# Hybrid block of gated recurrence, causal convolution and MLP, 1024 tokens

A Trainium2 kernel in Tile, and a series of changes to it. Each change is traced through the code, then its result is given.

The kernel normalises 16 meta rows and 1024 token rows, projects them through split high and low weight parts, runs a gated recurrence and a 31-tap convolution side by side, and finishes with an output projection and an MLP, in two halves of 512 tokens. Apart from a few constants set directly, every step is first recorded by `Plan.add` as an op on one of five engines, with predecessors found mainly from overlapping column ranges of the buffers it reads and writes. `forward` then simulates the ops and gives each tagged `Buf` one of a fixed number of places per tag, holding back up to `KEEP` places for buffers whose makers come earlier. `issue` creates the tiles in order of simulated start and calls each op's function, which builds the real instruction. Matmul and transpose results go to the PSUM tags `mm` and `tr`, the running convolution sums to `cv`, and some transposes and the warm-up matmuls to `cv` as well.

## The inputs

The reference program's inputs, by name, type and shape:

~~~text
x: float32 [1, 1024, 1024]
meta_tokens: float32 [16, 1024]
norm_mix_g: float32 [1, 1024]
w_in: float32 [1, 1024, 2048]
lru_conv_w: float32 [1, 4, 512]
lru_conv_b: float32 [1, 512]
lru_gate_a_w: float32 [1, 8, 64, 64]
lru_gate_a_b: float32 [1, 512]
lru_gate_x_w: float32 [1, 8, 64, 64]
lru_gate_x_b: float32 [1, 512]
lru_a_param: float32 [1, 512]
cc_conv_w: float32 [1, 31, 512]
cc_conv_b: float32 [1, 512]
cc_ln_g: float32 [1, 512]
cc_ln_b: float32 [1, 512]
out_norm_lru_g: float32 [1, 512]
out_norm_cc_g: float32 [1, 512]
w_out: float32 [1, 1024, 1024]
norm_mlp_g: float32 [1, 1024]
w_mlp_up: float32 [1, 1024, 4096]
w_mlp_down: float32 [1, 4096, 1024]
norm_final_g: float32 [1024]
~~~

## The kernel

This version passes the check below.

~~~python
import bisect
import heapq
from contextlib import ExitStack
import concourse.bass as bass
import concourse.tile as tile
from concourse import mybir
from concourse.masks import make_identity
from concourse._compat import with_exitstack
F32 = mybir.dt.float32
F32R = mybir.dt.float32r
BF16 = mybir.dt.bfloat16
I32 = mybir.dt.int32
AF = mybir.ActivationFunctionType
ALU = mybir.AluOpType
PSUM = bass.MemoryType.PSUM
P = 128
D = 1024
KD = D // P
META = 16
SEQ = 1024
T = META + SEQ
TA = META + 512
DC = 512
NCT = DC // P
CW = 31
LW = 4
DFF = 4096
NF = DFF // P
NG = NF // 2
EPS = 1e-6
A1 = (0, 272)
A2 = (272, 528)
A1X = (META, 272)
B0 = (528, 1040)
PIECES = (A1, A2, B0)
(R_CB, R_GA, R_GX, R_AP, R_CCB, R_LNG, R_LNB, R_ONL, R_ONC) = range(9)
R_LW = 9
R_CW = R_LW + LW
NPAR = R_CW + CW
PER = {1: 4, 2: 4}
STAT = ("dve", "act", "act", "act")
NWARM = 70
START = 0.7
SLOT = 532
BUFS = {"s": 54, "w": 16, "c": NCT, "ty": 22, "mm": 4, "tr": 2, "cv": 2}
PSUM_TAGS = ("mm", "tr", "cv")
KEEP = {"s": 10, "w": 8, "c": 4, "ty": 6, "mm": 3, "tr": 1, "cv": 2}
SHAPES = {"s": SLOT, "w": 1024, "c": 30 + T, "ty": 16, "mm": 512, "tr": 512, "cv": 512}
TABLES = {AF.Sigmoid: 1, AF.Tanh: 2, AF.Exp: 3, AF.Sqrt: 4, AF.Gelu_apprx_tanh: 5, AF.Silu: 6}
G_FIN = 8
G_OUT = 12
class Buf:
    def __init__(self, plan, tag, dt):
        self.plan, self.tag, self.dt = plan, tag, dt
        self.real = None
        self.uses = 0
        self.log = []
    def __getitem__(self, key):
        rows, cols = key
        lo = cols.start or 0
        hi = SHAPES.get(self.tag, 4096) if cols.stop is None else cols.stop
        return Ref(self, lo, hi, rows)
class Ref:
    def __init__(self, buf, lo, hi, rows=slice(None), post=None):
        self.buf, self.lo, self.hi, self.rows, self.post = buf, lo, hi, rows, post
    def ap(self):
        a = self.buf.real[self.rows, self.lo:self.hi]
        return self.post(a) if self.post else a
    def view(self, fn):
        old = self.post
        return Ref(self.buf, self.lo, self.hi, self.rows,
                   fn if old is None else lambda a: fn(old(a)))
    def __getitem__(self, key):
        rows, cols = key
        lo = self.lo + (cols.start or 0)
        hi = self.hi if cols.stop is None else self.lo + cols.stop
        return Ref(self.buf, lo, hi, self.rows if rows == slice(None) else rows, self.post)
    @property
    def f32(self):
        return self.view(lambda a: a.bitcast(F32))
class Op:
    __slots__ = ("eng", "dur", "fn", "bufs", "prio", "seq", "preds", "succs", "table", "nbytes", "lat")
    def latency(self, s):
        if s.eng == self.eng and not self.nbytes:
            return 0.13 if self.eng in ("dve", "pool", "sp") else 0.0
        return self.lat
class Plan:
    def __init__(self, nc, pools):
        self.nc, self.pools = nc, pools
        self.ops = []
        self.offset = 0
        self.fences = []
    def buf(self, tag, dt=F32):
        return Buf(self, tag, dt)
    def fixed(self, real):
        b = Buf(self, None, None)
        b.real = real
        return b
    def add(self, eng, dur, fn, reads, writes, table=None, nbytes=0, after=()):
        op = Op()
        op.eng, op.dur, op.fn, op.table, op.nbytes = eng, dur, fn, table, nbytes
        op.seq = len(self.ops)
        op.prio = op.seq + self.offset
        op.succs = []
        op.lat = 0.9 if nbytes else 0.15
        preds = {o.seq: o for o in after}
        for refs, wr in ((reads, False), (writes, True)):
            for r in refs:
                bank = r.buf.tag in PSUM_TAGS
                for lo, hi, w, o in r.buf.log:
                    if (wr or w) and lo < r.hi and r.lo < hi or bank and o.eng != eng:
                        preds[o.seq] = o
        for refs, wr in ((reads, False), (writes, True)):
            for r in refs:
                if wr:
                    r.buf.log = [e for e in r.buf.log if not (r.lo <= e[0] and e[1] <= r.hi)]
                r.buf.log.append((r.lo, r.hi, wr, op))
        preds.pop(op.seq, None)
        op.preds = list(preds.values())
        for o in op.preds:
            o.succs.append(op)
        op.bufs = list({id(r.buf): r.buf for r in list(reads) + list(writes)
                        if r.buf.tag is not None}.values())
        for b in op.bufs:
            b.uses += 1
        self.ops.append(op)
        return op
    def forward(self, prio):
        ops = self.ops
        free = {k: list(range(n)) for k, n in BUFS.items()}
        left = {}
        todo = {k: [] for k in BUFS}
        held = set()
        maker = {}
        for o in ops:
            for b in o.bufs:
                left[b] = b.uses
                k = (o.seq, o.seq)
                if b not in maker or maker[b] > k:
                    maker[b] = k
        for b, k in maker.items():
            todo[b.tag].append(k)
        for v in todo.values():
            v.sort()
        engs = ("pe", "act", "dve", "pool", "sp")
        wait = {e: [] for e in engs}
        busy = {e: 0.0 for e in engs}
        table = None
        dma_free = 0.0
        events = []
        npred = [len(o.preds) for o in ops]
        ready = [0.0] * len(ops)
        start = [0.0] * len(ops)
        for o in ops:
            if not o.preds:
                heapq.heappush(events, (START, 0, o.seq, "ready"))
        t = 0.0
        done = 0
        while done < len(ops):
            if not events:
                stuck = sorted(i for e in engs for i in wait[e])[:12]
                raise RuntimeError(f"no buffers left: {free} "
                                   f"{[(ops[i[1]].eng, i) for i in stuck]}")
            t = events[0][0]
            while events and events[0][0] <= t + 1e-9:
                _, _, k, what = heapq.heappop(events)
                if what == "ready":
                    heapq.heappush(wait[ops[k].eng], (prio[k], k))
                elif what == "end":
                    for b in ops[k].bufs:
                        left[b] -= 1
                        if left[b] == 0:
                            free[b.tag].append(b.place)
            for e in engs:
                if busy[e] > t + 1e-9:
                    continue
                skipped = []
                while wait[e]:
                    item = heapq.heappop(wait[e])
                    o = ops[item[1]]
                    new = [b for b in o.bufs if b not in held]
                    need = {}
                    for b in new:
                        need[b.tag] = need.get(b.tag, 0) + 1
                    if any(len(free[b.tag]) - need[b.tag]
                           < min(KEEP[b.tag], bisect.bisect_left(todo[b.tag], maker[b]))
                           for b in new):
                        skipped.append(item)
                        continue
                    for b in new:
                        held.add(b)
                        b.place = free[b.tag].pop(0)
                        todo[b.tag].remove(maker[b])
                    dur = o.dur
                    if o.table is not None and o.table != table:
                        dur += 1.28
                        table = o.table
                    start[o.seq] = t
                    busy[e] = end = t + dur
                    if o.nbytes:
                        dma_free = end = max(dma_free, end + 0.65) + o.nbytes / 360e3
                    done += 1
                    heapq.heappush(events, (busy[e], 2, o.seq, "free"))
                    heapq.heappush(events, (end + o.lat, 1, o.seq, "end"))
                    for s in o.succs:
                        npred[s.seq] -= 1
                        ready[s.seq] = max(ready[s.seq], end + o.latency(s))
                        if npred[s.seq] == 0:
                            heapq.heappush(events, (ready[s.seq], 0, s.seq, "ready"))
                    break
                for item in skipped:
                    heapq.heappush(wait[e], item)
        self.length = t
        return start
    def schedule(self):
        start = self.forward([o.prio for o in self.ops])
        return sorted(self.ops, key=lambda o: (start[o.seq], o.seq))
    def issue(self):
        n = 0
        for o in self.schedule():
            for b in o.bufs:
                if b.real is None:
                    n += 1
                    b.real = self.pools[b.tag].tile([P, SHAPES[b.tag]], b.dt, name=f"{b.tag}_{n}",
                                                    tag=f"{b.tag}{b.place}", bufs=1)
            o.fn()
def width(r):
    return r.hi - r.lo
@with_exitstack
def hymba_kernel(
    ctx: ExitStack,
    tc: tile.TileContext,
    x, meta, norm_mix_g, w_in, lru_conv_w, lru_conv_b, gate_a_w, gate_a_b,
    gate_x_w, gate_x_b, a_param, cc_conv_w, cc_conv_b, cc_ln_g, cc_ln_b,
    on_lru_g, on_cc_g, w_out, norm_mlp_g, w_up, w_down, norm_final_g,
    out,
):
    nc = tc.nc
    const = ctx.enter_context(tc.tile_pool(name="const", bufs=1))
    sb = ctx.enter_context(tc.tile_pool(name="sb", bufs=1))
    ps = ctx.enter_context(tc.tile_pool(name="ps", bufs=1, space=PSUM))
    pools = {k: (ps if k in PSUM_TAGS else sb) for k in BUFS}
    pl = Plan(nc, pools)
    def refs(*a):
        return [r for r in a if isinstance(r, Ref)]
    def val(v):
        return v.ap() if isinstance(v, Ref) else v
    def in_psum(r):
        return r.buf.tag in PSUM_TAGS
    def act(o, i, func, scale=1.0, bias=None, accum=None):
        n = width(i)
        dur = 0.01 + 0.000916 * n + (0.0 if func == AF.Copy else 0.042)
        dur += 0.09 * len(refs(bias, accum)) + 0.115 * len(refs(scale))
        def fn():
            kw = {}
            if bias is not None:
                kw["bias"] = val(bias)
            if accum is not None:
                kw["accum_out"] = val(accum)
            if func == AF.Copy and not isinstance(scale, Ref):
                nc.scalar.copy(val(o), val(i))
            else:
                nc.scalar.activation(out=val(o), in_=val(i), func=func, scale=val(scale), **kw)
        return pl.add("act", dur, fn, refs(i, scale, bias), refs(o, accum), TABLES.get(func))
    def tt(o, a, b, op, eng="dve"):
        n = width(o)
        e = nc.vector if eng == "dve" else nc.gpsimd
        dur = 0.069 + 0.001042 * n if eng == "dve" else 0.16 + 0.0021 * n
        return pl.add(eng, dur, lambda: e.tensor_tensor(out=val(o), in0=val(a), in1=val(b), op=op),
                      refs(a, b), [o])
    def stt(o, a, s, b, op0, op1):
        dur = 0.07 + 0.06 * isinstance(s, Ref) + 0.001042 * width(o)
        return pl.add("dve", dur, lambda: nc.vector.scalar_tensor_tensor(
            out=val(o), in0=val(a), scalar=val(s), in1=val(b), op0=op0, op1=op1),
            refs(a, s, b), [o])
    def ts(o, a, s1, op0, s2=None, op1=None, after=()):
        dur = 0.07 + 0.06 * len(refs(s1, s2)) + (0.001042 if in_psum(a) or in_psum(o) else 0.00052) * width(o)
        def fn():
            kw = {} if op1 is None else {"op1": op1}
            nc.vector.tensor_scalar(out=val(o), in0=val(a), scalar1=val(s1), scalar2=val(s2),
                                    op0=op0, **kw)
        return pl.add("dve", dur, fn, refs(a, s1, s2), [o], after=after)
    def vcopy(o, i):
        return pl.add("dve", 0.07 + 0.00104 * width(o),
                      lambda: nc.vector.tensor_copy(val(o), val(i)), [i], [o])
    def vset(o, v):
        return pl.add("dve", 0.05, lambda: nc.vector.memset(val(o), v), [], [o])
    def recip(o, i):
        return pl.add("dve", 0.1, lambda: nc.vector.reciprocal(out=val(o), in_=val(i)), [i], [o])
    def scan(o, a, b, init):
        return pl.add("dve", 0.13 + 0.00104 * width(o), lambda: nc.vector.tensor_tensor_scan(
            out=val(o), data0=val(a), data1=val(b), initial=val(init),
            op0=ALU.mult, op1=ALU.add), refs(a, b, init), [o])
    def bn(mv, srcs):
        st = tiny(6 * len(srcs))
        for n, i in enumerate(srcs):
            o = st[:, 6 * n:6 * n + 6]
            pl.add("dve", 0.6, lambda o=o, i=i: nc.vector.bn_stats(out=val(o), in_=val(i)), [i], [o])
        pl.add("dve", 0.08, lambda: nc.vector.bn_aggr(out=val(mv), in_=val(st)), [st], [mv])
    def mms(o, pairs, start=True, stop=True):
        n = width(o)
        dur = len(pairs) * (0.0025 + max(n, 256) / 2400.0)
        last = len(pairs) - 1
        def fn():
            for k, (a, b) in enumerate(pairs):
                nc.tensor.matmul(val(o), val(a), val(b), start=start and k == 0,
                                 stop=stop and k == last)
        rd = [r for p in pairs for r in p]
        return pl.add("pe", dur, fn, rd, [o])
    def trs(items):
        dur = 0.11 * len(items)
        def fn():
            for o, i, rows in items:
                nc.tensor.transpose(val(o), val(i), ident.real[:rows, :rows])
        return pl.add("pe", dur, fn, [i for _, i, _ in items] + [ident[:, 0:P]],
                      [o for o, _, _ in items])
    def dma(o, src, nbytes, q="sp", after=()):
        e = nc.sync if q == "sp" else nc.gpsimd
        return pl.add(q, 0.47 if q == "sp" else 1.02, lambda: e.dma_start(val(o), src), [], [o],
                      nbytes=nbytes, after=after)
    def store(dst, i, nbytes):
        return pl.add("sp", 0.47, lambda: nc.sync.dma_start(dst, val(i)), [i], [], nbytes=nbytes)
    def slot(dt=F32, w=512):
        return pl.buf("s", dt)[:, 0:w]
    def tiny(w):
        return pl.buf("ty")[:, 0:w]
    def bank(tag):
        return pl.buf(tag)[:, 0:512]
    class prio:
        def __init__(self, off):
            self.off = off
        def __enter__(self):
            pl.offset += self.off
        def __exit__(self, *a):
            pl.offset -= self.off
    BG = 200000
    def cfix(shape, dt, name):
        return pl.fixed(const.tile(shape, dt, name=name))
    ident = cfix([P, P], F32, "ident")
    make_identity(nc, ident.real)
    ones2 = cfix([P, 2], F32R, "ones2")
    epst = cfix([P, 1], F32, "epst")
    warm = cfix([P, 1], F32, "warm")
    junk = cfix([P, 512], BF16, "junk")
    gT = cfix([P, 16], F32, "gT")
    prm = cfix([P, NCT * NPAR], F32, "prm")
    sp8 = cfix([P, NCT], F32, "sp8")
    nsp8 = cfix([P, NCT], F32, "nsp8")
    carry = cfix([P, NCT * 4], F32, "carry")
    nc.gpsimd.memset(epst.real, EPS)
    nc.gpsimd.memset(warm.real, 1.0)
    for h in range(2):
        nc.vector.tensor_copy(ones2.real[:, h:h + 1], warm.real)
    act(warm[:, 0:1], epst[:, 0:1], AF.Sqrt)
    def pc_(ct, r):
        return prm[:, ct * NPAR + r:ct * NPAR + r + 1]
    def newton(y, t, v):
        tt(t, y, y, ALU.mult)
        stt(t, t, -0.5, v, ALU.mult, ALU.mult)
        stt(y, t, 1.5, y, ALU.add, ALU.mult)
    def rsqrt_(v, n):
        y, t = tiny(n), tiny(n)
        ts(y.view(lambda a: a.bitcast(I32)), v.view(lambda a: a.bitcast(I32)), -0.5, ALU.mult,
           1597463007.0, ALU.add)
        for _ in range(3):
            newton(y, t, v)
        return y
    def rstd_of(ss, n, cnt):
        v = tiny(n)
        ts(v, ss, 1.0 / cnt, ALU.mult, EPS, ALU.add)
        return rsqrt_(v, n)
    def rstd_fast(ss, n, cnt):
        v, y, t = tiny(n), tiny(n), tiny(n)
        act(y, ss, AF.Sqrt, scale=1.0 / cnt, bias=epst[:, 0:1])
        ts(v, ss, 1.0 / cnt, ALU.mult, EPS, ALU.add)
        recip(y, y)
        newton(y, t, v)
        return y
    def scaled_splits(items):
        for hi, lo, src, g in items:
            act(hi, src, AF.Copy, scale=g)
        for hi, lo, src, g in items:
            stt(lo, src, g, hi.f32, ALU.mult, ALU.subtract)
    def split(hi, lo, src, eng="dve"):
        act(hi, src, AF.Copy)
        tt(lo, src, hi.f32, ALU.subtract, eng)
    def scaled_split(hi, lo, src, g):
        act(hi, src, AF.Copy, scale=g)
        stt(lo, src, g, hi.f32, ALU.mult, ALU.subtract)
    xf = x.rearrange("b s d -> (b s) d")
    of = out.rearrange("b s d -> (b s) d")
    w_in2 = w_in.rearrange("l d n -> (l d) n")
    def load_x(rows, src):
        t = []
        for h in range(2):
            s = slot()
            dma(s[0:rows, :], src[:, h * 512:(h + 1) * 512], rows * 2048)
            t.append(s)
        return t
    def wtile(dt=F32R):
        return pl.buf("w", dt)[:, 0:1024]
    k4 = lambda a: a.rearrange("p (k n) -> p k n", k=4)
    def load_cols(w, col):
        raws = []
        for h in range(2):
            r = wtile(F32)
            dma(r.view(k4), w[h * 512:(h + 1) * 512, col:col + 256].rearrange("(k p) n -> p k n", p=P),
                1 << 19)
            raws.append(r)
        return raws
    def load_win(col):
        return load_cols(w_in2, col)
    def split_w(src, eng="dve"):
        hi, lo = wtile(), wtile()
        act(hi, src, AF.Copy)
        tt(lo, src, hi.f32, ALU.subtract, eng)
        return hi, lo
    def prep_win(raws, eng="dve"):
        ws = [split_w(r, eng) for r in raws]
        return [[tuple(x[:, (k % 4) * 256 + j * P:(k % 4) * 256 + (j + 1) * P] for x in ws[k // 4])
                 for k in range(KD)] for j in range(2)]
    xt = [None] * 8
    gtmp = slot(w=256)
    xmeta = load_x(META, meta)
    xt[0] = load_x(P, xf[0:P])
    dma(gtmp[0:8, 0:128], norm_mix_g.rearrange("l (k p) -> (l k) p", p=P), 4096, "pool")
    dma(gtmp[0:8, 128:256], norm_mlp_g.rearrange("l (k p) -> (l k) p", p=P), 4096, "pool")
    xt[1] = load_x(P, xf[P:2 * P])
    raw_g = [load_win(1536)]
    xt[2] = load_x(P, xf[2 * P:3 * P])
    xt[3] = load_x(P, xf[3 * P:4 * P])
    raw_v = [load_win(1024)]
    for i in range(4, 8):
        xt[i] = load_x(P, xf[i * P:(i + 1) * P])
    raw_g.append(load_win(1536 + 256))
    par = slot()
    for v, r in ((lru_conv_b, R_CB), (gate_a_b, R_GA), (gate_x_b, R_GX), (a_param, R_AP),
                 (cc_conv_b, R_CCB), (cc_ln_g, R_LNG), (cc_ln_b, R_LNB), (on_lru_g, R_ONL),
                 (on_cc_g, R_ONC)):
        dma(par[r:r + 1, :], v, 2048, "pool")
    dma(par[R_LW:R_LW + LW, :], lru_conv_w.rearrange("l k c -> (l k) c"), 8192, "pool")
    dma(par[R_CW:R_CW + CW, :], cc_conv_w.rearrange("l k c -> (l k) c"), 65536, "pool")
    cbuf = [pl.buf("c") for _ in range(NCT)]
    for c in cbuf:
        pl.add("pool", 0.06, lambda c=c: nc.gpsimd.memset(val(c[:, 0:30]), 0.0), [], [c[:, 0:30]])
    tp = bank("tr")
    trs([(tp[:, 0:8], gtmp[0:8, 0:128], 8), (tp[:, 8:16], gtmp[0:8, 128:256], 8)])
    vcopy(gT[:, 0:16], tp[:, 0:16])
    wsrc = cfix([P, 256], BF16, "wsrc")
    pl.add("dve", 0.2, lambda: nc.vector.memset(wsrc.real, 1.0), [], [wsrc[:, 0:256]])
    wout = pl.buf("cv")[:, 0:256]
    with prio(BG):
        for _ in range(NWARM):
            pl.add("pe", 0.15, lambda: nc.tensor.matmul(
                val(wout), wsrc.real[:, 0:P], wsrc.real, start=True, stop=True),
                [wsrc[:, 0:256]], [wout])
    uT = {}
    def norm_rows(tiles, rf, stats="act"):
        n = len(tiles)
        ms = tiny(n)
        if any(r < P for _, r in tiles):
            vset(ms, 1.0)
        for i, (t, rows) in enumerate(tiles):
            m = ms[0:rows, i:i + 1]
            if rows == P and stats == "dve":
                mv = tiny(2)
                bn(mv, t)
                stt(m, mv[:, 0:1], mv[:, 0:1], mv[:, 1:2], ALU.mult, ALU.add)
            elif rows == P and stats == "mix":
                mv, a2 = tiny(2), tiny(1)
                act(junk[:, 0:512], t[0], AF.Square, scale=1.0 / 32.0, accum=a2)
                bn(mv, t[1:])
                stt(m, mv[:, 0:1], mv[:, 0:1], mv[:, 1:2], ALU.mult, ALU.add)
                stt(m, m, 0.5, a2, ALU.mult, ALU.add)
            else:
                a2 = tiny(2)
                for h in range(2):
                    act(junk[0:rows, 0:512], t[h][0:rows, :], AF.Square, scale=1.0 / 32.0,
                        accum=a2[0:rows, h:h + 1])
                tt(m, a2[0:rows, 0:1], a2[0:rows, 1:2], ALU.add)
        r = rf(ms, n, 1)
        for h in range(2):
            for i, (t, rows) in enumerate(tiles):
                ts(t[h][0:rows, :], t[h][0:rows, :], r[0:rows, i:i + 1], ALU.mult)
    def to_uT(tiles, half, off):
        ncols = sum(r for _, r in tiles)
        per = 512 // ncols
        for k0 in range(0, KD, per):
            b = bank("tr" if (k0 // per) % 2 else "cv")
            items = []
            col = 0
            for k in range(k0, k0 + per):
                for t, rows in tiles:
                    items.append((b[:, col:col + rows],
                                  t[k // 4][0:rows, (k % 4) * P:(k % 4 + 1) * P], rows))
                    col += rows
            trs(items)
            sp = []
            for k in range(k0, k0 + per):
                if (k, half) not in uT:
                    w = TA if half == 0 else 512
                    uT[(k, half)] = (slot(F32R, w), slot(F32R, w))
                hi, lo = uT[(k, half)]
                sp.append((hi[:, off:off + ncols], lo[:, off:off + ncols],
                           b[:, (k - k0) * ncols:(k - k0 + 1) * ncols], gT[:, k:k + 1]))
            scaled_splits(sp)
    def proj(w, piece, fine=False):
        half = 0 if piece[0] < TA else 1
        base = 0 if half == 0 else TA
        n = piece[1] - piece[0]
        o = piece[0] - base
        b = bank("mm")[:, 0:n]
        pairs = []
        for k in range(KD):
            hi, lo = uT[(k, half)]
            pk = [(w[k][0], hi[:, o:o + n]), (w[k][0], lo[:, o:o + n]),
                  (w[k][1], hi[:, o:o + n])]
            if fine:
                mms(b, pk, start=k == 0, stop=k == KD - 1)
            pairs += pk
        if not fine:
            mms(b, pairs)
        return b
    def g_evac(b, ct, piece):
        with prio(-400):
            act(cbuf[ct][:, 30 + piece[0]:30 + piece[1]], b, AF.Sigmoid)
    def v_evac(b, ct, piece):
        cs = cbuf[ct][:, 30 + piece[0]:30 + piece[1]]
        with prio(-400):
            tt(cs, b, cs, ALU.mult)
    X = [(t, P) for t in xt]
    norm_rows([(xmeta, META), X[0]], rstd_fast, STAT[0])
    norm_rows([X[1]], rstd_fast, STAT[1])
    to_uT([(xmeta, META), X[0], X[1]], 0, 0)
    wg = prep_win(raw_g[0], "pool")
    for ct in range(2):
        g_evac(proj(wg[ct], A1, True), ct, A1)
    norm_rows([X[2], X[3]], rstd_fast, STAT[2])
    to_uT([X[2], X[3]], 0, 272)
    for ct in range(2):
        g_evac(proj(wg[ct], A2, True), ct, A2)
    wv = prep_win(raw_v[0], "pool")
    norm_rows([X[4], X[5]], rstd_of, STAT[3])
    to_uT([X[4], X[5]], 1, 0)
    norm_rows([X[6], X[7]], rstd_of, STAT[3])
    to_uT([X[6], X[7]], 1, 256)
    for ct in range(2):
        for pc in (A1, A2):
            v_evac(proj(wv[ct], pc), ct, pc)
    tp = bank("tr")
    trs([(tp[:, ct * NPAR:(ct + 1) * NPAR], par[0:NPAR, ct * P:(ct + 1) * P], NPAR)
         for ct in range(NCT)])
    vcopy(prm[:, 0:NCT * NPAR], tp[:, 0:NCT * NPAR])
    gw = {}
    for name, src in (("a", gate_a_w), ("x", gate_x_w)):
        rw = slot()
        pl.add("pool", 0.3, lambda rw=rw: nc.gpsimd.memset(val(rw), 0.0), [], [rw])
        for o in range(2):
            dma(rw[o * 64:(o + 1) * 64, :].view(
                lambda a, o=o: a.rearrange("p (c n) -> p c n", c=NCT)[:, :, o * 64:(o + 1) * 64]),
                src.rearrange("l (c o) i j -> (l o) i c j", o=2)[o], 65536, "pool")
        hi = cfix([P, 512], F32R, f"gw_{name}_hi")[:, 0:512]
        lo = cfix([P, 512], F32R, f"gw_{name}_lo")[:, 0:512]
        split(hi, lo, rw)
        gw[name] = (hi, lo)
    ap_, na, ab, ex, dn, zz, z2, po = (tiny(NCT) for _ in range(8))
    vcopy(ap_, prm[:, 0:NCT * NPAR].view(
        lambda a: a.rearrange("p (c r) -> p c r", c=NCT)[:, :, R_AP]))
    ts(na, ap_, -1.0, ALU.mult)
    tt(ab, ap_, na, ALU.min)
    act(ex, ab, AF.Exp)
    ts(dn, ex, 2.0, ALU.add)
    recip(dn, dn)
    tt(zz, ex, dn, ALU.mult)
    tt(z2, zz, zz, ALU.mult)
    vset(po, 2.0 / 17.0)
    for n in (15, 13, 11, 9, 7, 5, 3, 1):
        tt(po, po, z2, ALU.mult)
        ts(po, po, 2.0 / n, ALU.add)
    tt(po, po, zz, ALU.mult)
    stt(po, na, 0.0, po, ALU.max, ALU.add)
    ts(sp8[:, 0:NCT], po, 8.0, ALU.mult)
    ts(nsp8[:, 0:NCT], po, -8.0, ALU.mult)
    def conv_pair(cts, half, after=()):
        off = META if half == 0 else TA
        acc = {ct: bank("cv") for ct in cts}
        for k in range(CW - 1, -1, -1):
            for ct in cts:
                src = cbuf[ct][:, off + k:off + k + 512]
                w = pc_(ct, R_CW + k)
                if k == CW - 1:
                    ts(acc[ct], src, w, ALU.mult, pc_(ct, R_CCB), ALU.add, after)
                else:
                    stt(acc[ct] if k else src, src, w, acc[ct], ALU.mult, ALU.add)
    def sumsq_rstd(sq):
        hi, lo = slot(F32R), slot(F32R)
        split(hi, lo, sq)
        b = bank("tr")
        for t in range(4):
            ts_ = slice(t * P, (t + 1) * P)
            mms(b[:, 2 * t:2 * t + 2], [(hi[:, ts_], ones2[:, 0:2]), (lo[:, ts_], ones2[:, 0:2])])
        return rstd_of(b[:, 0:8].view(lambda a: a.rearrange("p (t two) -> p t two", two=2)[:, :, 0]),
                       4, DC)
    def add_square(sq, y, first):
        if first:
            act(sq, y, AF.Square)
        else:
            t = slot()
            act(t, y, AF.Square)
            tt(sq, sq, t, ALU.add, "pool")
    def cc_finish(half):
        off = META if half == 0 else TA
        zs = []
        mv = tiny(8)
        for t in range(4):
            b = bank("tr")
            trs([(b[:, ct * P:(ct + 1) * P], cbuf[ct][:, off + t * P:off + (t + 1) * P], P)
                 for ct in range(NCT)])
            z = slot() if half == 0 else cbuf[t][:, 0:512]
            act(z, b, AF.Copy)
            bn(mv[:, 2 * t:2 * t + 2], [z])
            zs.append(z)
        v = tiny(4)
        ts(v, mv.view(lambda a: a.rearrange("p (t two) -> p t two", two=2)[:, :, 1]), EPS, ALU.add)
        r = rsqrt_(v, 4)
        for t in range(4):
            ts(zs[t], zs[t], mv[:, 2 * t:2 * t + 1], ALU.subtract, r[:, t:t + 1], ALU.mult)
        sq = slot()
        ys = []
        for ct in range(NCT):
            b = bank("tr")
            trs([(b[:, t * P:(t + 1) * P], zs[t][:, ct * P:(ct + 1) * P], P) for t in range(4)])
            y = cbuf[ct][:, off:off + 512]
            act(y, b, AF.Silu, scale=pc_(ct, R_LNG), bias=pc_(ct, R_LNB))
            add_square(sq, y, ct == 0)
            hi, lo = slot(F32R), slot(F32R)
            scaled_split(hi, lo, y, pc_(ct, R_ONC))
            ys.append((hi, lo))
        return ys, sumsq_rstd(sq)
    def xl_evac(ct, half, banks):
        n = TA if half == 0 else 512
        xl = slot(F32, 3 + n)
        cr = carry[:, ct * 4:ct * 4 + 3]
        if half == 0:
            vset(xl[:, 0:3], 0.0)
        else:
            vcopy(xl[:, 0:3], cr)
        col = 3
        with prio(-4000):
            for b in banks:
                act(xl[:, col:col + width(b)], b, AF.Copy)
                col += width(b)
        if half == 0:
            vcopy(cr, xl[:, n:n + 3])
        return xl
    def lru_front(ct, half, xl, st):
        n = TA if half == 0 else 512
        acc = slot(F32, n)
        ts(acc, xl[:, 3:3 + n], pc_(ct, R_LW + 3), ALU.mult, pc_(ct, R_CB), ALU.add)
        xc = xl[:, 0:n]
        for k in (2, 1, 0):
            stt(acc if k else xc, xl[:, k:k + n], pc_(ct, R_LW + k), acc, ALU.mult, ALU.add)
        hi, lo = slot(F32R, n), slot(F32R, n)
        split(hi, lo, xc)
        for name, row in (("a", R_GA), ("x", R_GX)):
            wh, wl = gw[name]
            cs = slice(ct * P, (ct + 1) * P)
            o = slot(F32, n)
            for p0, p1 in (((0, 272), (272, 528)) if half == 0 else ((0, 512),)):
                b = bank("tr" if half == 0 else "mm")[:, 0:p1 - p0]
                mms(b, [(wh[:, cs], hi[:, p0:p1]), (wl[:, cs], hi[:, p0:p1]),
                        (wh[:, cs], lo[:, p0:p1])])
                st["sig"] = act(o[:, p0:p1], b, AF.Sigmoid, bias=pc_(ct, row))
            st[name] = o
        st["xc"] = xc
    def lru_scan(cts, half, st, after=()):
        n = TA if half == 0 else 512
        sig = [st[ct]["sig"] for ct in cts] + list(after)
        prev = []
        for ct in cts:
            d = st[ct]
            d["th"] = slot(F32, n)
            prev.append(act_after(sig, d["th"], d["a"], AF.Tanh, sp8[:, ct:ct + 1]))
            tt(d["x"], d["x"], d["xc"], ALU.mult, "pool")
        nxt = []
        for ct in cts:
            d = st[ct]
            nxt.append(act_after(prev, d["a"], d["a"], AF.Exp, nsp8[:, ct:ct + 1]))
            act(d["xc"], d["a"], AF.Square)
            stt(d["th"], d["xc"], 1.0, d["th"], ALU.add, ALU.mult)
        fin = []
        for ct in cts:
            d = st[ct]
            fin.append(act_after(nxt, d["th"], d["th"], AF.Sqrt, 1.0))
            tt(d["x"], d["x"], d["th"], ALU.mult)
            cr = carry[:, ct * 4 + 3:ct * 4 + 4]
            scan(d["xc"], d["a"], d["x"], 0.0 if half == 0 else cr)
            if half == 0:
                vcopy(cr, d["xc"][:, n - 1:n])
                d["h"] = d["xc"][:, META:TA]
            else:
                d["h"] = d["xc"]
        return fin
    def act_after(after, o, i, func, scale):
        op = act(o, i, func, scale=scale)
        for a in after:
            if a not in op.preds:
                op.preds.append(a)
                a.succs.append(op)
        return op
    def gl_evac(banks):
        ge = slot()
        col = 0
        with prio(-4000):
            for b in banks:
                act(ge[:, col:col + width(b)], b, AF.Copy)
                col += width(b)
        return ge
    def lru_y(ct, h, sq):
        add_square(sq, h, ct == 0)
        hi, lo = slot(F32R), slot(F32R)
        scaled_split(hi, lo, h, pc_(ct, R_ONL))
        return hi, lo
    with prio(BG):
        conv_pair((0, 1), 0)
    for ct in range(2):
        g_evac(proj(wg[ct], B0), ct, B0)
    for ct in range(2):
        v_evac(proj(wv[ct], B0), ct, B0)
    raw_v.append(load_win(1024 + 256))
    for j, w in enumerate(prep_win(raw_g[1], "pool")):
        for pc in PIECES:
            g_evac(proj(w, pc), 2 + j, pc)
    for j, w in enumerate(prep_win(raw_v[1], "pool")):
        for pc in PIECES:
            v_evac(proj(w, pc), 2 + j, pc)
    with prio(BG):
        conv_pair((2, 3), 0)
    st = [dict() for _ in range(NCT)]
    for ct in range(NCT):
        if ct % 2 == 0:
            ws = prep_win(load_win(ct * P), "pool")
        w = ws[ct % 2]
        xl = xl_evac(ct, 0, [proj(w, A1), proj(w, A2)])
        lru_front(ct, 0, xl, st[ct])
    fin = lru_scan(range(NCT), 0, st)
    sqA = slot()
    geA = []
    for ct in range(NCT):
        if ct % 2 == 0:
            ws = prep_win(load_win(512 + ct * P), "pool")
        w = ws[ct % 2]
        geA.append(gl_evac([proj(w, A1X), proj(w, A2)]))
    for ct in range(NCT):
        act_after(fin, geA[ct], geA[ct], AF.Gelu_apprx_tanh, 1.0)
        tt(st[ct]["h"], st[ct]["h"], geA[ct], ALU.mult)
    yA = [lru_y(ct, st[ct]["h"], sqA) for ct in range(NCT)]
    markA = len(pl.ops) - 1
    rlA = sumsq_rstd(sqA)
    ycA, rcA = cc_finish(0)
    stB = [dict() for _ in range(NCT)]
    geB = []
    xlB = []
    for ct in range(NCT):
        if ct % 2 == 0:
            ws = prep_win(load_win(ct * P), "pool")
        w = ws[ct % 2]
        xlB.append(xl_evac(ct, 1, [proj(w, B0, True)]))
    def gl_b(ct):
        if ct % 2 == 0:
            wB.extend(prep_win(load_win(512 + ct * P), "pool"))
        geB.append(gl_evac([proj(wB[ct], B0, True)]))
    wB = []
    for ct in range(NCT):
        gl_b(ct)
    w_out2 = w_out.rearrange("l d n -> (l d) n")
    def out_proj(half, yl, yc, rl, rc, hv):
        u2T = None
        def weights(part, dh):
            ws = []
            for h in range(2):
                r = wtile(F32)
                r0 = part * 512 + h * 256
                dma(r.view(lambda a: a.rearrange("p (k n) -> p k n", k=2)),
                    w_out2[r0:r0 + 256, dh * 512:(dh + 1) * 512].rearrange("(k p) n -> p k n", p=P),
                    1 << 19)
                ws.append(split_w(r))
            return ws
        def chunk(ws, ys, r, dh, t):
            b = bank("mm")
            tsl = slice(t * P, (t + 1) * P)
            pairs = []
            for k in range(4):
                whi, wlo = ws[k // 2]
                wsl = slice((k % 2) * 512, (k % 2 + 1) * 512)
                yhi, ylo = ys[k]
                pairs += [(yhi[:, tsl], whi[:, wsl]), (yhi[:, tsl], wlo[:, wsl]),
                          (ylo[:, tsl], whi[:, wsl])]
            mms(b, pairs)
            stt(hv[t][dh], b, r[:, t:t + 1], hv[t][dh], ALU.mult, ALU.add)
        for dh in range(2):
            ws = weights(0, dh)
            for t in range(4):
                chunk(ws, yl, rl, dh, t)
        wc = [weights(1, dh) for dh in range(2)]
        for t in range(4):
            for dh in range(2):
                chunk(wc[dh], yc, rc, dh, t)
            if u2T is None and (half == 0 or t == 1):
                u2T = [(slot(F32R), slot(F32R)) for _ in range(KD)]
            if half == 0:
                mlp_norm(hv, (t,), u2T, rstd_of)
            elif t % 2 == 1:
                mlp_norm(hv, (t - 1, t), u2T, rstd_of)
        return u2T
    def row_rstd(hv, tts, rf):
        n = len(tts)
        ss = tiny(2 * n)
        for i, t in enumerate(tts):
            for h in range(2):
                act(junk[:, 0:512], hv[t][h], AF.Square, accum=ss[:, 2 * i + h:2 * i + h + 1])
        s2 = tiny(n)
        sv = [ss.view(lambda a, h=h: a.rearrange("p (n h) -> p n h", h=2)[:, :, h]) for h in (0, 1)]
        tt(s2, sv[0], sv[1], ALU.add)
        return rf(s2, n, D)
    def mlp_norm(hv, tts, u2T, rf):
        r = row_rstd(hv, tts, rf)
        n = len(tts)
        us = []
        for h in range(2):
            for i, t in enumerate(tts):
                u = slot()
                ts(u, hv[t][h], r[:, i:i + 1], ALU.mult)
                us.append(u)
        o = tts[0] * P
        per = PER[n] // n
        for k0 in range(0, KD, per):
            b = bank("tr" if (k0 // per) % 2 else "cv")
            trs([(b[:, (kk * n + i) * P:(kk * n + i + 1) * P],
                  us[((k0 + kk) // 4) * n + i][:, ((k0 + kk) % 4) * P:((k0 + kk) % 4 + 1) * P], P)
                 for kk in range(per) for i in range(n)])
            cols = slice(o, o + n * P)
            scaled_splits([(u2T[k0 + kk][0][:, cols], u2T[k0 + kk][1][:, cols],
                            b[:, kk * n * P:(kk + 1) * n * P], gT[:, 8 + k0 + kk:9 + k0 + kk])
                           for kk in range(per)])
    def load_resid(half, hv, after):
        for t in range(4):
            for dh in range(2):
                r0 = half * 512 + t * P
                dma(hv[t][dh], xf[r0:r0 + P, dh * 512:(dh + 1) * 512], 1 << 18, after=after)
    hA = [[slot(), slot()] for _ in range(4)]
    load_resid(0, hA, [pl.ops[markA]])
    u2A = out_proj(0, yA, ycA, rlA, rcA, hA)
    gate = [e[3] for e in u2A[KD - 1][1].buf.log if e[2]][-1:]
    for ct in range(NCT):
        lru_front(ct, 1, xlB[ct], stB[ct])
    with prio(BG):
        fin = lru_scan(range(NCT), 1, stB, gate)
        for ct in range(NCT):
            act_after(fin, geB[ct], geB[ct], AF.Gelu_apprx_tanh, 1.0)
            tt(stB[ct]["h"], stB[ct]["h"], geB[ct], ALU.mult)
        conv_pair((0, 1), 1, gate)
        conv_pair((2, 3), 1, gate)
    w_up2 = w_up.rearrange("l d n -> (l d) n")
    w_dn2 = w_down.rearrange("l f d -> (l f) d")
    def mlp_up(gs, u2T, cuts):
        ws, bs, hids = {}, {}, []
        for g in gs:
            ws[g] = prep_win(load_cols(w_up2, g * 256))
            bs[g] = [bank("mm"), bank("mm")]
        for c0, c1 in cuts:
            for g in gs:
                for j in range(2):
                    pairs = []
                    for k in range(KD):
                        hi, lo = u2T[k]
                        whi, wlo = ws[g][j][k]
                        pairs += [(whi, hi[:, c0:c1]), (whi, lo[:, c0:c1]), (wlo, hi[:, c0:c1])]
                    mms(bs[g][j][:, c0:c1], pairs)
        for g in gs:
            hid = []
            for j in range(2):
                r, hi, lo = slot(), slot(F32R), slot(F32R)
                act(r, bs[g][j], AF.Relu)
                act(hi, r, AF.Square)
                act(r, r, AF.Square)
                tt(lo, r, hi.f32, ALU.subtract)
                hid.append((hi, lo))
            hids.append(hid)
        return hids
    def mlp_down(gs, hids, hv, done=None, last=False):
        ws = []
        for g in gs:
            for j in range(2):
                r = wtile(F32)
                f0 = (2 * g + j) * P
                dma(r, w_dn2[f0:f0 + P, :], 1 << 19)
                ws.append(split_w(r))
        n = len(ws) - 1
        def mm(t, b, c0, c1):
            tsl, dsl = slice(t * P, (t + 1) * P), slice(c0, c1)
            for i, ((hhi, hlo), (whi, wlo)) in enumerate(zip(hids, ws)):
                mms(b, [(hhi[:, tsl], whi[:, dsl]), (hhi[:, tsl], wlo[:, dsl]),
                        (hlo[:, tsl], whi[:, dsl])], start=i == 0, stop=i == n)
        for t in range(4):
            if t == 3 and last:
                last_tile(t, hv, lambda *a: mm(3, *a))
                break
            for dh in range(2):
                b = bank("mm")
                mm(t, b, dh * 512, (dh + 1) * 512)
                tt(hv[t][dh], b, hv[t][dh], ALU.add)
            if done is not None:
                done(t)
    gf = []
    def finish(half, hv):
        def done(t):
            r = row_rstd(hv, (t,), rstd_fast if half == 1 else rstd_of)
            for h in range(2):
                o = slot()
                if half == 0 or h == 1:
                    stt(o, hv[t][h], r[:, 0:1], gf[h], ALU.mult, ALU.mult)
                else:
                    act(o, hv[t][h], AF.Copy, scale=r[:, 0:1])
                    tt(o, o, gf[h], ALU.mult, "pool")
                put(half, t, h, o)
        return done
    def put(half, t, h, o):
        r0 = half * 512 + t * P
        store(of[r0:r0 + P, h * 512:(h + 1) * 512], o, 1 << 18)
    def last_tile(t, hv, mm):
        h0, h1 = hv[t]
        ss = [tiny(1) for _ in range(3)]
        b = bank("mm")
        mm(b, 0, 512)
        tt(h0, b, h0, ALU.add)
        act(junk[:, 0:512], h0, AF.Square, accum=ss[0])
        tt(h0, h0, gf[0], ALU.mult)
        for i in range(2):
            c = slice(i * 256, (i + 1) * 256)
            b = bank("mm")
            mm(b[:, 0:256], 512 + i * 256, 768 + i * 256)
            tt(h1[:, c], b[:, 0:256], h1[:, c], ALU.add)
            act(junk[:, 0:256], h1[:, c], AF.Square, accum=ss[1 + i])
            tt(h1[:, c], h1[:, c], gf[1][:, c], ALU.mult)
            if i == 0:
                tt(ss[0], ss[0], ss[1], ALU.add)
                bias = tiny(1)
                ts(bias, ss[0], 1.0 / D, ALU.mult, EPS, ALU.add)
        v, y, tm = tiny(1), tiny(1), tiny(1)
        act(y, ss[2], AF.Sqrt, scale=1.0 / D, bias=bias)
        ts(v, ss[2], 1.0 / D, ALU.mult, bias, ALU.add)
        recip(y, y)
        newton(y, tm, v)
        o0, o1 = slot(), slot()
        act(o0, h0, AF.Copy, scale=y)
        ts(o1, h1, y, ALU.mult)
        put(1, t, 1, o1)
        put(1, t, 0, o0)
    hB = u2B = None
    todo = []
    for half in range(2):
        u2T, hv = (u2A, hA) if half == 0 else (u2B, hB)
        for g in range(NG):
            first = half == 0 and g == 0
            if half == 0 and g < 2:
                if first:
                    hids = mlp_up((0, 1), u2T, ((0, 256), (256, 512)))
                hid = hids[g]
            else:
                hid, = mlp_up((g,), u2T, ((0, 512),))
            todo.append((half, g, hid, hv))
            if half == 1 and g == NG - 1:
                mlp_down((g - 1, g), todo[0][2] + todo[1][2], hv, finish(half, hv), True)
            elif len(todo) > 1:
                hf, gd, hd, hvd = todo.pop(0)
                mlp_down((gd,), hd, hvd, finish(hf, hvd) if gd == NG - 1 else None)
            if half == 1:
                continue
            if g == 5:
                for h in range(2):
                    s = slot()
                    dma(s, norm_final_g[h * 512:(h + 1) * 512].partition_broadcast(P),
                        1 << 18, "pool", after=[pl.ops[-1]])
                    gf.append(s)
            if g == G_FIN:
                sqB = slot()
                yB = [lru_y(ct, stB[ct]["h"], sqB) for ct in range(NCT)]
                rlB = sumsq_rstd(sqB)
                ycB, rcB = cc_finish(1)
            if g == G_OUT:
                hBt = [pl.buf("c") for _ in range(4)]
                hB = [[t[:, 0:512], t[:, 512:1024]] for t in hBt]
                load_resid(1, hB, ())
                u2B = out_proj(1, yB, ycB, rlB, rcB, hB)
    with tc.manual_schedule():
        pl.issue()
_INS = ['x', 'meta_tokens', 'norm_mix_g', 'w_in', 'lru_conv_w', 'lru_conv_b', 'lru_gate_a_w',
        'lru_gate_a_b', 'lru_gate_x_w', 'lru_gate_x_b', 'lru_a_param', 'cc_conv_w', 'cc_conv_b',
        'cc_ln_g', 'cc_ln_b', 'out_norm_lru_g', 'out_norm_cc_g', 'w_out', 'norm_mlp_g',
        'w_mlp_up', 'w_mlp_down', 'norm_final_g']
_OUTS = [((1, 1024, 1024), 'float32')]
def kernel(**inputs):
    import numpy as _np
    import concourse.bacc as _bacc
    import concourse.tile as _tile
    from concourse import mybir as _mybir
    from concourse.bass_utils import run_bass_kernel_spmd as _run
    nc = _bacc.Bacc("TRN2", target_bir_lowering=False, num_devices=1)
    arrays, args = {}, []
    for name in _INS:
        a = _np.ascontiguousarray(inputs[name])
        arrays[f"in_{name}_dram"] = a
        args.append(nc.dram_tensor(f"in_{name}_dram", a.shape, _mybir.dt.from_np(a.dtype), kind="ExternalInput").ap())
    for i, (shape, dtype) in enumerate(_OUTS):
        dt = _mybir.dt.from_np(_np.dtype(dtype))
        args.append(nc.dram_tensor(f"out_{i}_dram", shape, dt, kind="ExternalOutput").ap())
    with _tile.TileContext(nc) as tc:
        hymba_kernel(tc, *args)
    r = _run(nc, [arrays], core_ids=[0])
    got = tuple(r.results[0][f"out_{i}_dram"] for i in range(len(_OUTS)))
    return got[0]
~~~

## The check

Each version is built for the chip and then run in the instruction-level simulator with its race detector on. The run must end, and the outputs must be finite and agree with the reference within bounds. A version can fail by a data race (a PSUM bank conflict among them), a semaphore race, a deadlock, NaN or inf, wrong values, a read of memory that it has not written, or a refusal by the build. The simulator fills memory that was never written with NaN and refuses most reads of bytes that still belong to an earlier tile. Tile gives a tile its slot at its first write; tiles of one tag take their slots in the order in which the code first writes them, while other ready work may be reordered; a deadlock over slots is found when the kernel is built.

## Change 1, to the kernel above

This one passes the check and is taken as given; a later change starts from it.

~~~diff
--- before.py
+++ after.py
@@ -737,20 +737,23 @@
     with prio(BG):
         conv_pair((2, 3), 0)
     st = [dict() for _ in range(NCT)]
-    for ct in range(NCT):
-        if ct % 2 == 0:
-            ws = prep_win(load_win(ct * P), "pool")
-        w = ws[ct % 2]
-        xl = xl_evac(ct, 0, [proj(w, A1), proj(w, A2)])
-        lru_front(ct, 0, xl, st[ct])
+    stB = [dict() for _ in range(NCT)]
+    xlB, geA, geB = [], [], []
+    for c0 in (0, 2):
+        ws = prep_win(load_win(c0 * P), "pool")
+        for j in range(2):
+            xl = xl_evac(c0 + j, 0, [proj(ws[j], A1), proj(ws[j], A2)])
+            lru_front(c0 + j, 0, xl, st[c0 + j])
+        for j in range(2):
+            xlB.append(xl_evac(c0 + j, 1, [proj(ws[j], B0, True)]))
     fin = lru_scan(range(NCT), 0, st)
     sqA = slot()
-    geA = []
-    for ct in range(NCT):
-        if ct % 2 == 0:
-            ws = prep_win(load_win(512 + ct * P), "pool")
-        w = ws[ct % 2]
-        geA.append(gl_evac([proj(w, A1X), proj(w, A2)]))
+    for c0 in (0, 2):
+        ws = prep_win(load_win(512 + c0 * P), "pool")
+        for j in range(2):
+            geA.append(gl_evac([proj(ws[j], A1X), proj(ws[j], A2)]))
+        for j in range(2):
+            geB.append(gl_evac([proj(ws[j], B0, True)]))
     for ct in range(NCT):
         act_after(fin, geA[ct], geA[ct], AF.Gelu_apprx_tanh, 1.0)
         tt(st[ct]["h"], st[ct]["h"], geA[ct], ALU.mult)
@@ -758,21 +761,6 @@
     markA = len(pl.ops) - 1
     rlA = sumsq_rstd(sqA)
     ycA, rcA = cc_finish(0)
-    stB = [dict() for _ in range(NCT)]
-    geB = []
-    xlB = []
-    for ct in range(NCT):
-        if ct % 2 == 0:
-            ws = prep_win(load_win(ct * P), "pool")
-        w = ws[ct % 2]
-        xlB.append(xl_evac(ct, 1, [proj(w, B0, True)]))
-    def gl_b(ct):
-        if ct % 2 == 0:
-            wB.extend(prep_win(load_win(512 + ct * P), "pool"))
-        geB.append(gl_evac([proj(wB[ct], B0, True)]))
-    wB = []
-    for ct in range(NCT):
-        gl_b(ct)
     w_out2 = w_out.rearrange("l d n -> (l d) n")
     def out_proj(half, yl, yc, rl, rc, hv):
         u2T = None
~~~

## Change 2, to the kernel above

~~~diff
--- before.py
+++ after.py
@@ -89,7 +89,6 @@
         self.nc, self.pools = nc, pools
         self.ops = []
         self.offset = 0
-        self.fences = []
     def buf(self, tag, dt=F32):
         return Buf(self, tag, dt)
     def fixed(self, real):
@@ -390,7 +389,7 @@
     xf = x.rearrange("b s d -> (b s) d")
     of = out.rearrange("b s d -> (b s) d")
     w_in2 = w_in.rearrange("l d n -> (l d) n")
-    def load_x(rows, src):
+    def load_x(rows, src, q="sp"):
         t = []
         for h in range(2):
             s = slot()
@@ -457,12 +456,13 @@
     uT = {}
     def norm_rows(tiles, rf, stats="act"):
         n = len(tiles)
+        stats = [stats] * n if isinstance(stats, str) else stats
         ms = tiny(n)
         if any(r < P for _, r in tiles):
             vset(ms, 1.0)
         for i, (t, rows) in enumerate(tiles):
             m = ms[0:rows, i:i + 1]
-            if rows == P and stats == "dve":
+            if stats[i] == "dve":
                 mv = tiny(2)
                 bn(mv, t)
                 stt(m, mv[:, 0:1], mv[:, 0:1], mv[:, 1:2], ALU.mult, ALU.add)
~~~

The change removes `fences`, adds an unused `q` parameter to `load_x`, and makes `norm_rows` turn a string `stats` into a list, testing `stats[i] == "dve"` without `rows == P`. Two things are to be checked: whether the `elif` comparing `stats` with `"mix"` still selects the branch each call needs, and whether for `xmeta` every `bn` and `stt` operand covers only written rows and matches `m`.

`norm_rows` has five calls. `STAT` holds "dve" once and "act" three times, never "mix". Since `stats` is now a list, `stats == "mix"` compares a list with a string and is always false, which takes nothing from any call. The four "act" calls cover 128-row tiles and reach `else`.

The first call gives `stats` = ["dve", "dve"] for `[(xmeta, META), X[0]]`. At i = 0, `rows` is 16 and `stats[i] == "dve"` is true. Then `m = ms[0:rows, i:i + 1]` spans 16 partitions, while `mv = tiny(2)` spans 128, and so do `mv[:, 0:1]` and `mv[:, 1:2]`. The `stt` on `m` writes 16 partitions from operands of 128. The Trainium skill's SBUF page says an instruction carries a single count of active channels, so `scalar_tensor_tensor` cannot be built when `issue` calls `o.fn()`.

A second fault precedes it in the branch: `bn` reads all 128 rows of slots where `load_x` wrote `s[0:rows, :]`, leaving 112 rows unloaded. Its operands agree in shape, so only execution would expose that, and the build stops first.

Verdict: the build refuses it.

Result: the version was refused by the build.

~~~text
AssertionError: scalar_tensor_tensor partition size mismatch: AP[0] has 16 partitions, AP[1] has 128 partitions
  line 1019, in kernel: hymba_kernel(tc, *args)
  line 997, in hymba_kernel: pl.issue()
  line 225, in issue: o.fn()
  line 272, in <lambda>: return pl.add("dve", dur, lambda: nc.vector.scalar_tensor_tensor(
~~~

## Change 3, on top of change 1

~~~diff
--- before.py
+++ after.py
@@ -89,7 +89,6 @@
         self.nc, self.pools = nc, pools
         self.ops = []
         self.offset = 0
-        self.fences = []
     def buf(self, tag, dt=F32):
         return Buf(self, tag, dt)
     def fixed(self, real):
@@ -390,7 +389,7 @@
     xf = x.rearrange("b s d -> (b s) d")
     of = out.rearrange("b s d -> (b s) d")
     w_in2 = w_in.rearrange("l d n -> (l d) n")
-    def load_x(rows, src):
+    def load_x(rows, src, q="sp"):
         t = []
         for h in range(2):
             s = slot()
@@ -466,12 +465,6 @@
                 mv = tiny(2)
                 bn(mv, t)
                 stt(m, mv[:, 0:1], mv[:, 0:1], mv[:, 1:2], ALU.mult, ALU.add)
-            elif rows == P and stats == "mix":
-                mv, a2 = tiny(2), tiny(1)
-                act(junk[:, 0:512], t[0], AF.Square, scale=1.0 / 32.0, accum=a2)
-                bn(mv, t[1:])
-                stt(m, mv[:, 0:1], mv[:, 0:1], mv[:, 1:2], ALU.mult, ALU.add)
-                stt(m, m, 0.5, a2, ALU.mult, ALU.add)
             else:
                 a2 = tiny(2)
                 for h in range(2):
@@ -481,7 +474,11 @@
         r = rf(ms, n, 1)
         for h in range(2):
             for i, (t, rows) in enumerate(tiles):
-                ts(t[h][0:rows, :], t[h][0:rows, :], r[0:rows, i:i + 1], ALU.mult)
+                x, g = t[h][0:rows, :], r[0:rows, i:i + 1]
+                if rows == P:
+                    ts(x, x, g, ALU.mult)
+                else:
+                    act(x, x, AF.Copy, scale=g)
     def to_uT(tiles, half, off):
         ncols = sum(r for _, r in tiles)
         per = 512 // ncols
~~~

The change drops `fences` and the `"mix"` branch, gives `load_x` an unused `q`, and scales tiles of fewer than 128 rows in `norm_rows` by an `AF.Copy` activation. Two things are to be checked: whether the in-place `act` on `xmeta` applies `r[0:rows, i:i + 1]` to exactly its loaded rows before `to_uT`, and whether no call needs the removed branch or the outer `x`.

For `xmeta`, `rows` is `META` = 16, so `x` is partitions 0 to 15 and columns 0 to 511 of each slot. That is the region `load_x` filled through `s[0:rows, :]`, and `g` is one column of `r` over the same 16 partitions. `scale` is a `Ref`, so `act` issues `nc.scalar.activation`. The Trainium skill's ScalarE page gives its result as func(scale * in + bias), which for `AF.Copy` without bias is `x * g`. The op lists `x` as read and as written, so `Plan.add` places it behind the load and the `AF.Square` reads. The `trs` in `to_uT` reads `[0:rows, ...]` of the same columns and gets this op as a predecessor. The 128-row tiles keep `ts`.

`STAT` is ("dve", "act", "act", "act"), so each tile enters the "dve" branch or `else`. The assignment makes `x` local to `norm_rows`, whose body reads no kernel argument of that name, and `xf` was derived from it earlier. `q` is not passed on, so `dma` keeps its default "sp". `fences` has no reader.

Verdict: it passes the check.

Result: the version passed the check.

## Change 4, to the kernel above

~~~diff
--- before.py
+++ after.py
@@ -457,12 +457,13 @@
     uT = {}
     def norm_rows(tiles, rf, stats="act"):
         n = len(tiles)
+        stats = [stats] * n if isinstance(stats, str) else stats
         ms = tiny(n)
         if any(r < P for _, r in tiles):
             vset(ms, 1.0)
         for i, (t, rows) in enumerate(tiles):
             m = ms[0:rows, i:i + 1]
-            if rows == P and stats == "dve":
+            if stats[i] == "dve":
                 mv = tiny(2)
                 bn(mv, t)
                 stt(m, mv[:, 0:1], mv[:, 0:1], mv[:, 1:2], ALU.mult, ALU.add)
~~~

The change makes `norm_rows` expand a string `stats` into one entry per tile and choose the `bn` path by `stats[i] == "dve"`, without the `rows == P` condition. Two things are to be checked: whether the branch taken for `xmeta` reads only its 16 loaded rows and writes `m` from operands of equal partition count, and whether the `stats == "mix"` test still serves every caller.

`load_x(META, meta)` writes `s[0:rows, :]` with `rows` = 16 in two slots and returns the full 128-partition references. The first call passes `STAT[0]`, "dve", which becomes ["dve", "dve"]. At i = 0 the tile is `xmeta`, and `stats[i] == "dve"` sends it to the `bn` path, since the row count is no longer asked.

There `bn(mv, t)` reads 128 rows of each slot, 112 of them never loaded. That fault is one of data: `bn_stats` and `bn_aggr` have operands of 128 partitions on both sides and can be built. Next comes `stt(m, mv[:, 0:1], mv[:, 0:1], mv[:, 1:2], ALU.mult, ALU.add)`. Its output `m = ms[0:rows, i:i + 1]` has 16 partitions, and its inputs, columns of `tiny(2)`, have 128. When `issue` calls this op's `o.fn()`, `scalar_tensor_tensor` is given unequal partition counts and the build ends, before any unloaded row is read.

`stats == "mix"` is now a list against a string, false for every call. `STAT` contains only "dve" and "act", so no caller depended on it.

Verdict: the build refuses it.

Result: the version was refused by the build.

~~~text
AssertionError: scalar_tensor_tensor partition size mismatch: AP[0] has 16 partitions, AP[1] has 128 partitions
  line 1020, in kernel: hymba_kernel(tc, *args)
  line 998, in hymba_kernel: pl.issue()
  line 226, in issue: o.fn()
  line 273, in <lambda>: return pl.add("dve", dur, lambda: nc.vector.scalar_tensor_tensor(
~~~
